# A change to a kernel

A Trainium2 kernel in raw Bass. Each change is traced through the code before it is run; then its result is given, and at the end why.

## The inputs

From the reference program:

~~~python
D_MODEL = 1024
BATCH = 1
SEQ = 256
DEPTH = 1
D_MIX = D_MODEL
D_A = D_MIX // 2
D_B = D_MIX - D_A
A_GROUPS = 8
A_GROUP_DIM = D_A // A_GROUPS
CHUNK = 128
B_HEADS = 8
HEAD_DIM = D_B // B_HEADS
DILATED_BRANCHES = ((128, 1), (512, 4), (2048, 16))
ROPE_THETA = 10000.0
D_IN = 2 * D_A + 3 * D_B
N_KEYS = 128
N_EXPERTS = N_KEYS * N_KEYS
PEER_HEADS = 8
PEER_TOPK = 16
D_KEY = 256
PEER_TOKEN_BLOCK = 128
EPS = 1e-6
DEPTH_2 = 2
CHUNK_2 = 64
QBLOCK = 128
HEAD_DIM_2 = 64
HEADS_A = 8
HEADS_B = 8
WIDTH_A = HEADS_A * HEAD_DIM_2
WIDTH_B = HEADS_B * HEAD_DIM_2
D_MIX_2 = WIDTH_A + WIDTH_B
IDX_HEADS = 8
IDX_DIM = 64
TOPK_MAX = 256
N_BUCKETS = 32
MAX_DISTANCE = 128
ALPHA = (2.0 * DEPTH_2) ** 0.25
DN_BETA = (8.0 * DEPTH_2) ** -0.25
LN_EPS = 1e-5
SPLIT_SIZES = (WIDTH_A, WIDTH_A, WIDTH_A, WIDTH_A,
               WIDTH_B, WIDTH_B, WIDTH_B, WIDTH_B,
               IDX_HEADS * IDX_DIM, IDX_DIM, IDX_HEADS)
N_IN = int(sum(SPLIT_SIZES))
def setup_inputs(seed=0):
    out = dict(first_inputs(seed))
    for name, value in second_inputs(seed + 1).items():
        if name != "x":
            out[name + "_2"] = value
    return out
def setup_inputs(seed=0):
    import zlib
    import numpy as np
    out = dict(_drawn_inputs(seed))
    spreads = {}
    factors = {'ln_v_g': 3.63,
     'ln_v_b': 3.498,
     'b_spatial': 3.227,
     'out_norm_a_g': 3.397,
     'out_norm_b_g': 3.49,
     'norm2_g': 3.085,
     'final_norm_g': 2.819,
     'rel_bias_2': 6.848}
    for name, (base, spread) in spreads.items():
        noise = np.random.default_rng([zlib.crc32(name.encode()), seed]).standard_normal(out[name].shape)
        drawn = base * np.exp(spread * noise) if base else spread * noise
        out[name] = __import__('jax').numpy.asarray(drawn.astype(out[name].dtype))
    for name, factor in factors.items():
        out[name] = (out[name] * factor).astype(out[name].dtype)
    return out
~~~

## The kernel

This version passes the check below. Parts that the changes do not touch are left out, as marked.

~~~python
import math
from contextlib import ExitStack
import numpy as np
import concourse.bass as bass
from concourse import mybir
F32 = mybir.dt.float32
F32R = mybir.dt.float32r
U32 = mybir.dt.uint32
ALU = mybir.AluOpType
ACT = mybir.ActivationFunctionType
AX = mybir.AxisListType
P = 128
T = 256
NB = T // P
D = 1024
KC = D // P
HD = 64
NH = 8
NK = 128
TOPK = 16
LAYERS = 2
EPS = 1e-6
LN_EPS = 1e-5
SCALE = HD ** -0.5
ALPHA = (2.0 * LAYERS) ** 0.25
BIG = 1e30
GONE = 3e38
SLOTS = 3
UNIT = 1024
U_AHEAD = 66
BEFORE_PICKS = U_AHEAD - 2 * SLOTS
QUADS = T // 4
AMID = NK - U_AHEAD
FIRST_AMID = QUADS - AMID
DOWN_TURNS = 20
IDX_TOPK = 64
N_PICK = IDX_TOPK // 8
BUCKETS = 32
SPAN = 2 * T
TABLE = NH * SPAN
def constants():
# ... lines 42 to 46 left out
    cos, sin = np.cos(ang), np.sin(ang)
# ... lines 48 to 53 left out
    parts["iota"] = np.tile(np.arange(P), (P, 1))
# ... lines 55 to 65 left out
    hot = np.zeros((P, SPAN))
# ... lines 67 to 75 left out
EARLY = 2 * NB * HD + NB * T + SPAN
U_IN = 0
U_OUT = U_IN + 20
U_QUERY = U_OUT + 8
U_PEER1 = U_QUERY + 16
U_AMID = U_PEER1 + U_AHEAD
U_DOWN = U_PEER1 + NK
U_LAYER = U_DOWN + NK
UNITS_PER_LAYER = 9 * 4 + 1 + 8
U_KI = [U_LAYER + layer * UNITS_PER_LAYER + 4 for layer in range(LAYERS)]
TURN_AT = 6 * DOWN_TURNS + 2
FIRST_CHUNKS = [4, 5, 6, 7, 0, 1, 2, 3]
G_OUT, G_QUERY, G_LAYER, G_PER_LAYER = 5, 7, 11, 12
FIRST_GROUPS = ["q", "k", "v", "v_a", "u_a"]
FIRST_COLUMNS = (2, 3, 4, 1, 0)
def first_plan():
    before = {3: [("relative", 0)], 10: [("turned", 0)], 11: [("scores", 0)], 13: [("scores", 1), ("exps", 0)],
              15: [("probs", 0), ("exps", 1)], 16: [("values", 0), ("moments_v", 0)],
              17: [("probs", 1), ("root_v", 0), ("center_v", 0)], 18: [("values", 1), ("scale_v", 0)]}
    steps = []
    for n in range(4 * len(FIRST_GROUPS)):
        steps += before.get(n, []) + [("unit", n)]
        if n % 4 == 3:
            steps.append(("out", n // 4))
    return steps
OUT_ORDER = [(0, 2), (0, 3), (1, 2), (1, 3), (0, 0), (0, 1), (1, 0), (1, 1)]
OUT_WHOLE = len(OUT_ORDER) - SLOTS
LAYER_OUT = [(0, 0), (0, 1), (1, 0), (1, 1), (0, 2), (0, 3), (1, 2), (1, 3)]
LAST_UNIT = 36
LAYER_GROUPS = ["qI", "kI", "qA", "kA", "qB", "kB", "vB", "vA", "gA", "gB"]
def layer_plan():
    before = {6: [("turn_w", 0)], 7: [("index", 0), ("top", 0)], 9: [("index", 1)], 10: [("bias", 0)],
              14: [("stick_z", 0)], 15: [("stick_z", 1)], 16: [("top", 1), ("stick_exp", 0)], 17: [("stick_exp", 1)],
              18: [("stick_ln", 0)], 19: [("stick_ln", 1)],
              20: [("stick_sp", 0), ("stick_sp", 1)], 21: [("tail", 0)], 22: [("tail", 1)],
              23: [("tail_exp", 0), ("scores", 0)], 24: [("tail_exp", 1)], 25: [("exps", 0)],
              27: [("probs", 0), ("bias", 1)], 28: [("values", 0)], 29: [("scores", 1)],
# ... lines 113 to 117 left out
            n += 1
        steps.append(("out", j))
    return steps + [("gate_b", 0)]
def finished_before(quad):
    return max(0, quad - FIRST_AMID - 1)
def units_through(g):
    if g < G_OUT:
        return U_IN + 4 * (g + 1)
    if g < G_QUERY:
        return U_OUT + 4 * (g - G_OUT + 1)
    if g < G_LAYER:
        return U_QUERY + 4 * (g - G_QUERY + 1)
    layer, j = divmod(g - G_LAYER, G_PER_LAYER)
    return U_LAYER + layer * UNITS_PER_LAYER + (4 if j == 0 else 4 * j + 1)
def seat(h):
    return (h % 2) * (NH // 2) + h // 2
def program(nc, x, consts, cols, rows, wsT, bsT, skT, w_in, w_out, w_query, exp_u, exp_v, w2, w2_ki, w2_wi, w_out2,
            lng2, rel_bias, scratch, skewed, x_kept, out):
    where, _ = constants()
    with ExitStack() as ctx:
        sb = lambda name, shape, dt=F32: ctx.enter_context(nc.sbuf_tensor(name, shape, dt))
        psum = lambda name, shape: ctx.enter_context(nc.psum_tensor(name, shape, F32))
        sem = lambda name: ctx.enter_context(nc.semaphore(name))
        def home(first):
            n = (first - (nc.sbuf_base + 31) // 32 * 32) % 512
            if n:
                sb(f"gap{nc.sbuf_base}", [P, n // 4])
        H = sb("H", [P, NK, T])
# ... lines 146 to 149 left out
        def const(name):
            first, n = where[name]
            return cst_early[:, first:first + n] if first < EARLY else cst[:, first - EARLY:first - EARLY + n]
        ident, iota, suffix, ones = const("ident"), const("iota"), const("suffix"), const("ones")
        cos = const("cos").rearrange("p (b c) -> p b c", b=NB)
        sin = const("sin").rearrange("p (b c) -> p b c", b=NB)
        dilated = const("dilated").rearrange("p (b c) -> p b c", b=NB)
        admit = const("admit").rearrange("p (b c) -> p b c", b=NB)
        X = sb("X", [P, NB, D])
# ... lines 159 to 162 left out
        RB = sb("RB", [P, T])
        GF = sb("GF", [KC, P])
# ... lines 165 to 170 left out
        stat = sb("stat", [P, NB, 16])
# ... lines 172 to 175 left out
        PICKT = sb("PICKT", [P, 3, T])
# ... lines 177 to 180 left out
        WI = sb("WI", [P, NB, NH])
        zeros = sb("zeros", [P, P])
        primer = sb("primer", [P, 1])
        m8 = sb("m8", [P, 8])
        at = [0]
        def place(n):
            v = flat[:, at[0]:at[0] + n]
            at[0] += n
            assert at[0] <= NK * T
            return v
        XN = place(2048).rearrange("p (b d) -> p b d", b=NB)
        SM = place(2048).rearrange("p (h s) -> p h s", h=NH)
        PT = place(2048).rearrange("p (h k t) -> p h k t", h=NH, k=NB)
        MIX = place(2048).rearrange("p (b d) -> p b d", b=NB)
        shared_end = at[0]
        keysT = place(2 * NK).rearrange("p (a k) -> p a k", a=2)
        UA = place(1024).rearrange("p (b d) -> p b d", b=NB)
        VA = place(1024).rearrange("p (b d) -> p b d", b=NB)
        ATT = place(1024).rearrange("p (b d) -> p b d", b=NB)
        VV = place(1024).rearrange("p (b d) -> p b d", b=NB)
        QK = place(2048).rearrange("p (b d) -> p b d", b=NB)
        QKT = place(2048).rearrange("p (c t) -> p c t", c=KC)
        WST = place(1024).rearrange("p (g q) -> p g q", g=NH)
        LV = place(1024)
        LVG, LVB = LV[:, 0:512], LV[:, 512:1024]
        ROT = place(1024).rearrange("p (n d) -> p n d", n=2)
        relb = place(NH)
        relrow = place(SPAN)
        SM1 = place(2048).rearrange("p (h s) -> p h s", h=NH)
        assert at[0] <= 24576
        HOT = X[:, :, :].rearrange("p b (n e) -> p b n e", e=P)
        at[0] = U_AHEAD * T
        QT = place(4096).rearrange("p (n t) -> p n t", n=2 * NH)
        SS = place(4096).rearrange("p (b n k) -> p b n k", b=NB, n=2 * NH)
        WK = place(4096).rearrange("p (b n k) -> p b n k", b=NB, n=2 * NH)
        CAND = WK.rearrange("p b n k -> p (b n k)").rearrange("p (b h k) -> p b h k", b=NB, h=NH)
        V16 = place(512).rearrange("p (b n k) -> p b n k", b=NB, n=2 * NH)
        IX = place(512).bitcast(U32).rearrange("p (b n k) -> p b n k", b=NB, n=2 * NH)
        IXF = place(512).rearrange("p (b n k) -> p b n k", b=NB, n=2 * NH)
        SC = place(256).rearrange("p (b h k) -> p b h k", b=NB, h=NH)
        CI = place(256).bitcast(U32).rearrange("p (b h k) -> p b h k", b=NB, h=NH)
        CH = IX.rearrange("p b (a h) k -> p a b h k", a=2)
        PICK = place(768).rearrange("p (a b n) -> p a b n", a=3, b=NB)
        CWK = QT.rearrange("p n t -> p (n t)").rearrange("p (b h k) -> p b h k", b=NB, h=NH)
        at[0] = shared_end
        FT = [place(1024).rearrange("p (c t) -> p c t", c=4) for _ in range(5)]
        QIT, QAT, KAT, QBT, KBT = FT
        KW, KD = place(256), PICKT[:, 2, :]
        TM = [place(1024).rearrange("p (b d) -> p b d", b=NB) for _ in range(4)]
        VAT, GAT, VBT, GBT = TM
        Z = place(3072).rearrange("p (h q) -> p h q", h=NH)
        SP_ = place(3072).rearrange("p (h q) -> p h q", h=NH)
        EA = place(3072).rearrange("p (h q) -> p h q", h=NH)
        BT = place(3072).rearrange("p (h c) -> p h c", h=NH)
        BM = XN.rearrange("p b d -> p (b d)").rearrange("p (h s) -> p h s", h=NH)
        SCO = place(768).rearrange("p (n s) -> p n s", n=3)
        MASK = PICKT[:, 0:NB, :]
        FG = SM.rearrange("p h s -> p (h s)")[:, 0:D]
        LNW = place(2048)
        LNG, LNB = LNW[:, 0:D], LNW[:, D:2 * D]
        XTF = XN.rearrange("p b d -> p (b d)").rearrange("p (c t) -> p c t", c=KC)
        W4 = psum("W4", [P, 4, 512])
        A4 = psum("A4", [P, 4, 512])
        IOTA, TG = A4[:, 0, 0:P], A4[:, 2:4, 0:T]
        CF = W4[:, 3, :].rearrange("p (a b h k) -> p a b h k", a=2, b=NB, h=NH)
        EQ = A4[:, :, :].rearrange("p b n -> p (b n)").rearrange("p (h k j) -> p h k j", h=NH, k=TOPK)
        SECOND = A4[:, 0, 0:P].rearrange("p (h k) -> p h k", h=NH)
        W8 = W4[:, :, :].rearrange("p b (c t) -> p (b c) t", c=2)
        A8 = A4[:, :, :].rearrange("p b (c t) -> p (b c) t", c=2)
        const_in = sem("const_in")
        small_in = [sem(f"small_in{n}") for n in range(4)]
        slot_in = [sem(f"slot_in{n}") for n in range(SLOTS)]
        unit_used = sem("unit_used")
        rest_in = sem("rest_in")
        x1_in, iota_set = sem("x1_in"), sem("iota_set")
        amid_gelu, rest_gelu = sem("amid_gelu"), sem("rest_gelu")
        x_in, late_in, ln_in, bias_out, bias_in = sem("x_in"), sem("late_in"), sem("ln_in"), sem("bias_out"), sem("bias_in")
        wst_in = sem("wst_in")
        dve_step, act_step = sem("dve_step"), sem("act_step")
        sq_done, sqrt_done, rows_ready = sem("sq_done"), sem("sqrt_done"), sem("rows_ready")
        tr_done, tr_act, tr_dve = sem("tr_done"), sem("tr_act"), sem("tr_dve")
        grp_free = [sem("grp_free0"), sem("grp_free1")]
# ... lines 263 to 266 left out
        gmax_ready, gexp_done, pick_ready, pickT_done, pickT_ready = (sem(n) for n in (
            "gmax_ready", "gexp_done", "pick_ready", "pickT_done", "pickT_ready"))
        u_gelu = sem("u_gelu")
        hot_ready, gate_done, gate_act, gate_dve = sem("hot_ready"), sem("gate_done"), sem("gate_act"), sem("gate_dve")
        hot_act, hot_abs = sem("hot_act"), sem("hot_abs")
        col_done = sem("col_done")
        h_final, xt_done, xt_kept, v_done, v_back, end_gain = (sem(n) for n in (
            "h_final", "xt_done", "xt_kept", "v_done", "v_back", "end_gain"))
        r_ready, rb_done, rb_ready, x_back = sem("r_ready"), sem("rb_done"), sem("rb_ready"), sem("x_back")
        end_turned, end_kept = sem("end_turned"), sem("end_kept")
        rel_done, rel_out = sem("rel_done"), sem("rel_out")
        z_done, z_ready, z_ln, sp_ready, tail_done, tail_sub, stick_exp, stick_done = (sem(n) for n in (
# ... lines 279 to 282 left out
        zero_ready, layer_x = sem("zero_ready"), sem("layer_x")
        kept, x_saved = sem("kept"), sem("x_saved")
        hi_done, lo_done, tr_lo = sem("hi_done"), sem("lo_done"), sem("tr_lo")
# ... lines 286 to 295 left out
            def load(src):
                u = unit[0]
                if u >= SLOTS:
                    sp.wait_ge(lo_done, u - SLOTS + 1)
                sp.dma_start(ring[:, u % SLOTS, :], src).then_inc(slot_in[u % SLOTS], 16)
                unit[0] += 1
# ... lines 302 to 349 left out
            def split_low(u):
                slot = u % SLOTS
                pool.wait_ge(hi_done, u + 1)
                pool.tensor_tensor(ringl[:, slot, :], ring[:, slot, :], ringh[:, slot, :].bitcast(F32), ALU.subtract)\
                    .then_inc(lo_done, 1)
# ... lines 355 to 397 left out
        def _(pe):
            unit = [0]
            grp = [0]
            def used(ins):
                ins.then_inc(unit_used, 1)
                unit[0] += 1
            def arrived():
                u = unit[0]
                pe.wait_ge(lo_done, u + 1)
                return ringh[:, u % SLOTS, :], ringl[:, u % SLOTS, :]
            def product(dst, stationary, moving, start, stop):
                passes = ((0, 0), (0, 1), (1, 0))
                for n, (a, b) in enumerate(passes):
                    last = pe.matmul(dst, stationary[a], moving[b], start=start and n == 0, stop=stop and n == 2,
                                     skip_group_check=True)
                return last
            def begin_group():
                g = grp[0]
                if g >= 2:
                    pe.wait_ge(grp_free[g % 2], 2 * (g // 2))
                return 2 * (g % 2)
            def end_group():
                grp[0] += 1
# ... lines 421 to 453 left out
            def group_rows(n=None):
                b0 = begin_group()
                for j in range(4):
                    if n is not None:
                        split_chunks(n, j)
                    unit_rows(b0, j)
                end_group()
            def group_cols(n=None):
                b0 = begin_group()
                for j in range(4):
                    if n is not None:
                        split_chunks(n, j)
                    unit_cols(b0, j)
                end_group()
            def transpose_pass(src, ready, before):
                for tb in range(NB):
                    pe.wait_ge(ready, before + tb + 1)
                    for c in range(KC):
                        last = pe.transpose(W8[:, c, tb * P:(tb + 1) * P], src[:, tb, c * P:(c + 1) * P], ident)
                        if tb == NB - 1 and c % 2:
                            last.then_inc(tr_done, 1)
            def split_chunks(n, j):
                pe.wait_ge(tr_lo, 4 * n + j + 1)
            pe.wait_ge(const_in, 16)
            transpose_pass(XN, rows_ready, 0)
            for step, arg in first_plan():
                if step == "unit":
                    if arg == 4:
# ... lines 482 to 489 left out
                elif step == "relative":
                    pe.wait_ge(small_in[0], 16)
                    pe.wait_ge(late_in, 32)
                    pe.matmul(A4[0:NH, 3, :], relb[0:BUCKETS, :], const("bucket")[0:BUCKETS, :], start=True, stop=True)\
                        .then_inc(rel_done, 1)
                elif step == "turned":
                    split_chunks(0, 3)
                    transpose_pass(QK, rows_ready, NB)
                elif step == "scores":
                    if arg:
                        pe.wait_ge(sco_read, arg)
# ... lines 501 to 527 left out
            def turn_half(half, ready, before):
                for tb in range(NB):
                    pe.wait_ge(ready, before + tb + 1)
                    for c in range(4 * half, 4 * half + 4):
                        last = pe.transpose(W8[:, c, tb * P:(tb + 1) * P], MIX[:, tb, c * P:(c + 1) * P], ident)
                        if tb == NB - 1 and c % 2:
                            last.then_inc(tr_done, 1)
            def rows_part(u, b0, j, tb, first, final):
# ... lines 536 to 538 left out
                for kk in range(2):
# ... lines 540 to 542 left out
                    pe.matmul(A4[:, b0 + tb, :], XTl[:, k, t], wh[:, kk, :], start=False, stop=False, skip_group_check=True)
                pe.wait_ge(lo_done, u + 1)
                for kk in range(2):
                    last = pe.matmul(A4[:, b0 + tb, :], XTh[:, 2 * j + kk, t], wl[:, kk, :], start=False,
                                     stop=final and kk == 1, skip_group_check=True)
                return last
            turn_half(1, rows_ready, 2 * NB)
            pe.wait_ge(wst_in, 32)
            pe.wait_ge(att_out, NB)
            pe.wait_ge(vn_ready, NB)
# ... lines 553 to 572 left out
                    elif j == 1:
                        last.then_inc(tb_done, 1)
            grp[0] = G_QUERY
            transpose_pass(XN, rows_ready, 3 * NB)
            for g in range(4):
                group_cols(None if g else 2)
            pe.wait_ge(rest_in, 16)
# ... lines 580 to 588 left out
            def up_part(slot, dst, chunks):
                for k in chunks:
                    f = slice(k * P, (k + 1) * P)
                    last = product(dst, (ringh[:, slot, f], ringl[:, slot, f]), (XTh[:, k, :], XTl[:, k, :]),
                                   k == 0, k == KC - 1)
                return last
            def up(slot, bank):
                up_part(slot, W4[:, bank, 0:T], range(KC)).then_inc(unit_used, 1)
            def down(slot, part, first=False, final=False):
                for m in range(KC):
                    f = slice(m * P, (m + 1) * P)
                    if first and m == 4:
                        pe.wait_ge(col_done, AMID)
                    last = product(A8[:, m, :], (ringh[:, slot, f], ringl[:, slot, f]), (Hh[:, part, :], Hl[:, part, :]),
                                   first and m % 2 == 0, final and m % 2 == 1)
                last.then_inc(unit_used, 1)
            def ahead(i, s):
                pe.wait_ge(lo_done, SLOTS * i + (U_PEER1 + s + 1))
                pe.wait_ge(u_gelu, SLOTS * i + (s + 1))
                up((U_PEER1 + s) % SLOTS, s)
            with pe.Fori(0, U_AHEAD // SLOTS - 1) as i:
                for s in range(SLOTS):
                    ahead(i, s)
            pe.wait_ge(pick_ready, NB)
            for a in range(3):
                for tb in range(NB):
                    last = pe.transpose(A8[:, a, tb * P:(tb + 1) * P], PICK[:, a, tb, :], ident)
            last.then_inc(pickT_done, 1)
            for s in range(SLOTS):
                ahead(U_AHEAD // SLOTS - 1, s)
            pe.wait_ge(u_gelu, SLOTS + U_AHEAD)
            pe.wait_ge(pickT_ready, 1)
            for q in range(QUADS):
                pe.wait_ge(hot_ready, q + 1)
                pe.wait_ge(hot_act, q + 1)
                pe.wait_ge(gate_act, q + 1)
                pe.wait_ge(gate_dve, q + 1)
                for n in range(4):
                    last = pe.matmul(W4[:, q % 2, n * NK:(n + 1) * NK], HOT[:, 0, 4 * (q % 2) + n, :],
                                     HOT[:, 1, 4 * (q % 2) + n, :], start=True, stop=True)
                last.then_inc(gate_done, 1)
                if q >= FIRST_AMID:
                    j = q - FIRST_AMID
                    pe.wait_ge(lo_done, U_AMID + j + 1)
                    if j >= 2:
                        pe.wait_ge(amid_gelu, j - 1)
                    up((U_AMID + j) % SLOTS, 2 + j % 2)
            pe.wait_ge(lo_done, U_DOWN + 1)
            pe.wait_ge(hl_done, 1)
            pe.wait_ge(end_gain, 16)
            pe.transpose(W4[:, 0, 0:KC], GF[:], ident[0:KC, 0:KC]).then_inc(end_turned, 1)
            down(U_DOWN % SLOTS, 0, first=True)
            pe.wait_ge(lo_done, U_DOWN + 2)
# ... lines 642 to 664 left out
                def product_out(name):
                    g = g0 + LAYER_GROUPS.index(name)
                    pe.wait_ge(grp_free[g % 2], 2 * (g // 2 + 1))
# ... lines 668 to 811 left out
        def _(act):
            steps = [0]
            squares = [0]
            def step(ins):
                ins.then_inc(act_step, 1)
                steps[0] += 1
                act.wait_ge(act_step, steps[0])
            def rms(tb, src, junk, width, slot):
                step(act.activation(junk, src, ACT.Square, accum_out=stat[:, tb, slot:slot + 1]))
                step(act.activation(stat[:, tb, slot + 1:slot + 2], stat[:, tb, slot:slot + 1], ACT.Copy,
                                    scale=1.0 / width, bias=EPS))
                act.activation(stat[:, tb, slot + 2:slot + 3], stat[:, tb, slot + 1:slot + 2], ACT.Sqrt)\
                    .then_inc(sqrt_done, 1)
            split = [0]
            def split_high(end):
                for u in range(split[0], end):
                    act.wait_ge(slot_in[u % SLOTS], 16 * (u // SLOTS + 1))
                    if u >= SLOTS:
                        act.wait_ge(unit_used, u - SLOTS + 1)
                    if u in U_KI:
                        act.wait_ge(late_in, 32)
                        raw = ring[:, u % SLOTS, :].rearrange("p (k n) -> p k n", k=KC)
                        act.activation(raw[:, :, HD:HD + NH], w_idx[:, U_KI.index(u), :, :], ACT.Copy).then_inc(wi_set, 1)
                        act.wait_ge(wi_set, U_KI.index(u) + 1)
                    act.activation(ringh[:, u % SLOTS, :], ring[:, u % SLOTS, :], ACT.Copy).then_inc(hi_done, 1)
                split[0] = end
            def group_done(g):
                split_high(units_through(g) + 2)
                act.wait_ge(unit_used, units_through(g))
            def transposed_high(n, g, chunks=range(KC), seen=0):
                for at, c in enumerate(chunks, seen):
                    act.wait_ge(tr_done, KC // 2 * n + at // 2 + 1)
                    scale = 1.0 if g is None else gain[:, g, c:c + 1]
                    act.activation(XTh[:, c, :], W8[:, c, :], ACT.Copy, scale=scale).then_inc(tr_act, 1)
            act.dma_start(X[:, 1, :], x[0, P:T, :]).then_inc(x1_in, 16)
            act.wait_ge(zero_ready, 1)
            step(act.activation(primer[:, 0:1], zeros[:, 0:1], ACT.Sqrt))
            for tb in range(NB):
                act.wait_ge((x_in, x1_in)[tb], 16)
                rms(tb, X[:, tb, :], XN[:, tb, :], D, 0)
            split_high(1)
            act.wait_ge(small_in[1], 16)
            transposed_high(0, 0)
            for step_name, arg in first_plan():
                if step_name == "unit":
                    split_high(U_IN + arg + SLOTS)
                elif step_name == "relative":
                    act.wait_ge(rel_done, 1)
                    act.activation(relrow[0:NH, :], A4[0:NH, 3, :], ACT.Copy).then_inc(rel_out, 1)
                elif step_name == "out" and FIRST_GROUPS[arg] not in "qk":
                    if FIRST_GROUPS[arg] == "u_a":
                        step(act.activation(primer[:, 0:1], zeros[:, 0:1], ACT.Gelu_apprx_tanh))
                        transposed_high(2, 2, range(4, KC))
                    dst, f = {"v": (VV, ACT.Copy), "v_a": (VA, ACT.Gelu_apprx_tanh), "u_a": (UA, ACT.Gelu_apprx_tanh)}[
                        FIRST_GROUPS[arg]]
                    act.wait_ge(unit_used, units_through(arg))
                    for tb in range(NB):
                        act.activation(dst[:, tb, :], A4[:, 2 * (arg % 2) + tb, :], f).then_inc(grp_free[arg % 2], 1)
                elif step_name == "turned":
                    for b in range(2):
                        act.wait_ge(tr_done, 4 + b + 1)
                        act.activation(QKT[:, 2 * b:2 * b + 2, :], W8[:, 2 * b:2 * b + 2, :], ACT.Copy).then_inc(tr_act, 1)
                elif step_name == "exps":
                    act.wait_ge(att_max, arg + 1)
# ... lines 876 to 924 left out
            for tb in range(NB):
                act.wait_ge(keys_done, tb + 1)
                act.activation(SS[:, tb, 0:8, :].rearrange("p n k -> p (n k)"),
                               (W4, A4)[tb][:, 0:2, :].rearrange("p a b -> p (a b)"), ACT.Copy).then_inc(keys_act, 1)
            act.nop().then_inc(u_gelu, SLOTS)
            step(act.activation(primer[:, 0:1], zeros[:, 0:1], ACT.Gelu_apprx_tanh))
            def ahead(i, s):
                slot = (U_PEER1 + s) % SLOTS
                act.wait_ge(unit_used, SLOTS * i + (U_PEER1 + s + 1))
                act.wait_ge(slot_in[slot], 16 * i + 16 * ((U_PEER1 + s) // SLOTS + 2))
                act.activation(ringh[:, slot, :], ring[:, slot, :], ACT.Copy).then_inc(hi_done, 1)
                act.activation(H[:, bass.ds(SLOTS * i + s, 1), :].rearrange("p a t -> p (a t)"), W4[:, s, 0:T],
                               ACT.Gelu_apprx_tanh).then_inc(u_gelu, 1)
            with act.Fori(0, BEFORE_PICKS // SLOTS) as i:
                for s in range(SLOTS):
                    ahead(i, s)
            for tb in range(NB):
                act.wait_ge(gmax_ready, tb + 1)
                act.activation(PICK[:, 2, tb, :], PICK[:, 2, tb, :], ACT.Exp).then_inc(gexp_done, 1)
            for s in range(SLOTS):
                ahead(BEFORE_PICKS // SLOTS, s)
            act.wait_ge(pickT_done, 1)
            act.activation(PICKT[:].rearrange("p a t -> p (a t)"), A8[:, 0:3, :].rearrange("p a t -> p (a t)"), ACT.Copy)\
                .then_inc(pickT_ready, 1)
            act.wait_ge(rest_in, 16)
            act.wait_ge(pickT_ready, 1)
            act.activation(IOTA, iota, ACT.Copy).then_inc(iota_set, 1)
            def last_hot(quad):
                hot, tt = HOT[:, 1, 4 * (quad % 2) + 3, :], 4 * quad + 3
                act.activation(hot, iota, ACT.Abs, scale=-1.0, bias=PICKT[:, 1, tt:tt + 1]).then_inc(hot_abs, 1)
                act.wait_ge(hot_abs, quad + 1)
                act.activation(hot, hot, ACT.Relu, scale=-1.0, bias=1.0).then_inc(hot_act, 1)
            def copy_gates(quad):
                c = U_AHEAD + finished_before(quad)
                act.wait_ge(gate_dve, quad + 3)
                act.activation(H[:, c:NK, 4 * quad:4 * quad + 4],
                               W4[:, quad % 2, :].rearrange("p (t e) -> p e t", t=4)[:, c:NK, :],
                               ACT.Copy).then_inc(gate_act, 1)
            act.nop().then_inc(gate_act, 2)
            act.wait_ge(x_saved, 16)
            def column_high(col, part):
                act.wait_ge(h_final, col + 1)
                act.activation(Hh[:, part, :], H[:, bass.ds(col, 1), :].rearrange("p a t -> p (a t)"), ACT.Copy)\
                    .then_inc(hh_done, 1)
            def next_high(unit, slot_count, slot):
                act.wait_ge(unit_used, unit)
                act.wait_ge(slot_in[slot], slot_count)
                act.activation(ringh[:, slot, :], ring[:, slot, :], ACT.Copy).then_inc(hi_done, 1)
            ahead(BEFORE_PICKS // SLOTS + 1, 0)
            last_hot(0)
            ahead(BEFORE_PICKS // SLOTS + 1, 1)
            last_hot(1)
            ahead(BEFORE_PICKS // SLOTS + 1, 2)
            for q in range(QUADS):
                act.wait_ge(gate_done, q + 1)
                if q + 2 < QUADS:
                    last_hot(q + 2)
                copy_gates(q)
                if q == QUADS - 1:
                    column_high(0, 0)
                    column_high(1, 1)
                if q >= FIRST_AMID:
                    j = q - FIRST_AMID
                    gated = 4 * min(FIRST_AMID + j + 2, QUADS)
                    act.wait_ge(unit_used, U_AMID + j + 1)
                    if j >= 2:
                        act.wait_ge(col_done, j - 1)
# ... lines 992 to 1105 left out
        def _(dve):
            steps = [0]
            roots = [0]
            def step(ins):
                ins.then_inc(dve_step, 1)
                steps[0] += 1
                dve.wait_ge(dve_step, steps[0])
            def inverse_root(tb, slot):
                roots[0] += 1
                dve.wait_ge(sqrt_done, roots[0])
                step(dve.reciprocal(stat[:, tb, slot + 3:slot + 4], stat[:, tb, slot + 2:slot + 3]))
                return stat[:, tb, slot + 3:slot + 4]
            def transposed_low(n, g, chunks=range(KC)):
                for at, c in enumerate(chunks):
                    dve.wait_ge(tr_act, high_seen[0] + 2 * (at // 2) + 2)
                    scale = 1.0 if g is None else gain[:, g, c:c + 1]
                    ins = dve.scalar_tensor_tensor(out=XTl[:, c, :], in0=W8[:, c, :], scalar=scale,
                                                   in1=XTh[:, c, :].bitcast(F32), op0=ALU.mult, op1=ALU.subtract)
                    if c % 2:
                        ins.then_inc(tr_lo, 1)
                high_seen[0] += len(chunks)
            high_seen = [0]
            for tb in range(NB):
                r = inverse_root(tb, 0)
                dve.tensor_scalar(XN[:, tb, :], X[:, tb, :], r, None, ALU.mult).then_inc(rows_ready, 1)
            dve.wait_ge(small_in[1], 16)
            transposed_low(0, 0)
            for step_name, arg in first_plan():
                if step_name == "out" and FIRST_GROUPS[arg] in "qk":
                    dve.wait_ge(small_in[0], 16)
                    dve.wait_ge(unit_used, units_through(arg))
                    for tb in range(NB):
                        src = A4[:, 2 * (arg % 2) + tb, :].rearrange("p (h e c) -> p h e c", h=NH, e=2)
# ... lines 1139 to 1291 left out
                step(dve.reciprocal(gs[:, tb, 1, :], gs[:, tb, 0, :]))
                dve.tensor_tensor(gk, gk, gs[:, tb, 1, :].unsqueeze(2).broadcast_to([P, NH, TOPK]), ALU.mult)\
                    .then_inc(pick_ready, 1)
            dve.wait_ge(pickT_ready, 1)
            dve.nop().then_inc(gate_dve, 2)
            def hots(quad):
                first, s = 4 * quad, quad % 2
                for n in range(4):
                    tt = slice(first + n, first + n + 1)
                    dve.tensor_scalar(HOT[:, 0, 4 * s + n, :], IOTA, PICKT[:, 0, tt], PICKT[:, 2, tt],
                                      ALU.is_equal, ALU.mult)
                dve.tensor_tensor(HOT[:, 1, 4 * s:4 * s + 3, :], IOTA.unsqueeze(1).broadcast_to([P, 3, P]),
                                  PICKT[:, 1, first:first + 3].unsqueeze(2).broadcast_to([P, 3, P]), ALU.is_equal)\
                    .then_inc(hot_ready, 1)
            def apply_gates(quad):
                c = U_AHEAD + finished_before(quad)
                if c > U_AHEAD:
                    dve.wait_ge(col_done, c - U_AHEAD)
                h = H[:, 0:c, 4 * quad:4 * quad + 4]
                dve.tensor_tensor(h, W4[:, quad % 2, :].rearrange("p (t e) -> p e t", t=4)[:, 0:c, :], h, ALU.mult)\
                    .then_inc(gate_dve, 1)
            def finish_amid(j):
                col, gated = U_AHEAD + j, 4 * min(FIRST_AMID + j + 2, QUADS)
                dve.wait_ge(amid_gelu, j + 1)
                if gated < T:
                    dve.wait_ge(rest_gelu, j + 1)
                dve.wait_ge(gate_act, 2 + gated // 4)
                dve.tensor_tensor(H[:, col, 0:gated], TG[:, j % 2, 0:gated], H[:, col, 0:gated], ALU.mult)\
                    .then_inc(col_done, 1)
# ... lines 1321 to 1323 left out
            hots(1)
            dve.wait_ge(u_gelu, SLOTS + U_AHEAD)
            for q in range(QUADS):
                dve.wait_ge(gate_done, q + 1)
                apply_gates(q)
                if q + 2 < QUADS:
                    hots(q + 2)
                if q > FIRST_AMID:
                    finish_amid(q - FIRST_AMID - 1)
            def next_low(unit, slot):
                dve.wait_ge(hi_done, unit)
                dve.tensor_tensor(ringl[:, slot, :], ring[:, slot, :], ringh[:, slot, :].bitcast(F32), ALU.subtract)\
                    .then_inc(lo_done, 1)
            def column_low(col, part):
                dve.wait_ge(hh_done, col + 1)
                dve.tensor_tensor(Hl[:, part, :], H[:, bass.ds(col, 1), :].rearrange("p a t -> p (a t)"),
                                  Hh[:, part, :].bitcast(F32), ALU.subtract).then_inc(hl_done, 1)
# ... lines 1341 to 1362 left out
            def first_low(chunks):
                for at, c in enumerate(chunks):
                    dve.wait_ge(tr_act, high_seen[0] + at + 1)
                    ins = dve.scalar_tensor_tensor(out=XTl[:, c, :], in0=XTF[:, c, :], scalar=gain[:, 3, c:c + 1],
                                                   in1=XTh[:, c, :].bitcast(F32), op0=ALU.mult, op1=ALU.subtract)
                    if c % 2:
                        ins.then_inc(tr_lo, 1)
                high_seen[0] += len(chunks)
# ... lines 1371 to 1497 left out
                def add_half(tb, half):
                    g = g0 + 10 + half
                    c = slice(half * 512, (half + 1) * 512)
                    dve.scalar_tensor_tensor(out=X[:, tb, c], in0=X[:, tb, c], scalar=ALPHA,
                                             in1=A4[:, 2 * (g % 2) + tb, :], op0=ALU.mult, op1=ALU.add)\
                        .then_inc(grp_free[g % 2], 1)
                def moments(tb, half):
                    g = g0 + 10 + half
                    dve.wait_ge(grp_free[g % 2], 2 * (g // 2) + tb + 1)
                    return dve.bn_stats(bn[:, tb, half, :], X[:, tb, half * 512:(half + 1) * 512])
# ... lines 1508 to 1527 left out
def _groups(w, n):
    return w.reshape(4, 2, P, n, 512).transpose(3, 0, 2, 1, 4).reshape(n, 4, P, UNIT)
def kernel(**inputs):
# ... lines 1531 to 1562 left out
    for name, v in host.items():
        arrays[name] = _np.ascontiguousarray(v)
        args[name] = nc.dram_tensor(name, v.shape, _mybir.dt.from_np(v.dtype), kind="ExternalInput").ap()
    scratch = nc.dram_tensor("scratch", (NH, SPAN), _mybir.dt.float32, kind="Internal").ap()
    skewed = nc.dram_tensor("skewed", (P, TABLE + 1), _mybir.dt.float32, kind="Internal").ap()
    x_kept = nc.dram_tensor("x_kept", (T, D), _mybir.dt.float32, kind="Internal").ap()
    out = nc.dram_tensor("out", (1, T, D), _mybir.dt.float32, kind="ExternalOutput").ap()
# ... lines 1570 to 1573 left out
~~~

## The check

Each version is built for the chip and then run in the instruction-level simulator with its race detector on. The run must end, and the outputs must be finite and agree with the reference within bounds. A version can fail by a data race, a semaphore race, a deadlock, NaN or inf, wrong values, a read of memory that it has not written, or a refusal by the build. The simulator fills memory that was never written with NaN and refuses most reads of bytes that still belong to an earlier tile. The race detector takes semaphore waits and drains, with what follows from them, as order. Queue order serves between TensorE's matmuls and transposes, except in the row-tile case below; on another engine it does not order a compute instruction's write after an earlier compute instruction's read, whatever the distance. It also counts as data races, when nothing orders them, two engines on one PSUM bank and 32-partition quadrant, reads included; two matmuls from different row tiles of one tiling mode into one bank and quadrant; and two Pool instructions in which different Q7 cores both read or both write the same 16 partitions, the cores being counted from each operand's start partition. A wait on an engine's compute instruction covers its earlier compute instructions. Most reads of SBUF or PSUM bytes last written under another tensor's name are refused, padding included.

## Change 1, to the kernel above

~~~diff
--- before.py
+++ after.py
@@ -5,6 +5,7 @@
 from concourse import mybir
 F32 = mybir.dt.float32
 F32R = mybir.dt.float32r
+BF16 = mybir.dt.bfloat16
 U32 = mybir.dt.uint32
 ALU = mybir.AluOpType
 ACT = mybir.ActivationFunctionType
@@ -28,11 +29,13 @@
 SLOTS = 3
 UNIT = 1024
 U_AHEAD = 66
+WARM = 11
 BEFORE_PICKS = U_AHEAD - 2 * SLOTS
 QUADS = T // 4
 AMID = NK - U_AHEAD
-FIRST_AMID = QUADS - AMID
+FIRST_AMID = 1
 DOWN_TURNS = 20
+GATE_PARTS = 3
 IDX_TOPK = 64
 N_PICK = IDX_TOPK // 8
 BUCKETS = 32
@@ -118,6 +121,11 @@
             n += 1
         steps.append(("out", j))
     return steps + [("gate_b", 0)]
+def amid_after(quad):
+    if quad == QUADS - 1:
+        return AMID - 1
+    j = quad - FIRST_AMID
+    return j if 0 <= j < AMID - 1 else None
 def finished_before(quad):
     return max(0, quad - FIRST_AMID - 1)
 def units_through(g):
@@ -182,6 +190,7 @@
         zeros = sb("zeros", [P, P])
         primer = sb("primer", [P, 1])
         m8 = sb("m8", [P, 8])
+        GP = sb("GP", [P, GATE_PARTS, T], BF16)
         at = [0]
         def place(n):
             v = flat[:, at[0]:at[0] + n]
@@ -208,7 +217,9 @@
         relrow = place(SPAN)
         SM1 = place(2048).rearrange("p (h s) -> p h s", h=NH)
         assert at[0] <= 24576
-        HOT = X[:, :, :].rearrange("p b (n e) -> p b n e", e=P)
+        halves = X[:, :, :].rearrange("p b d -> p (b d)").bitcast(BF16)
+        FIRST_HOT = halves[:, 0:2 * 4 * P].rearrange("p (s n e) -> p s n e", s=2, n=4)
+        GATED_HOT = halves[:, 2 * 4 * P:4 * 4 * P * 2].rearrange("p (s n a e) -> p s n a e", s=2, n=4, a=GATE_PARTS)
         at[0] = U_AHEAD * T
         QT = place(4096).rearrange("p (n t) -> p n t", n=2 * NH)
         SS = place(4096).rearrange("p (b n k) -> p b n k", b=NB, n=2 * NH)
@@ -272,6 +283,7 @@
         col_done = sem("col_done")
         h_final, xt_done, xt_kept, v_done, v_back, end_gain = (sem(n) for n in (
             "h_final", "xt_done", "xt_kept", "v_done", "v_back", "end_gain"))
+        r1_ready = sem("r1_ready")
         r_ready, rb_done, rb_ready, x_back = sem("r_ready"), sem("rb_done"), sem("rb_ready"), sem("x_back")
         end_turned, end_kept = sem("end_turned"), sem("end_kept")
         rel_done, rel_out = sem("rel_done"), sem("rel_out")
@@ -474,8 +486,17 @@
                             last.then_inc(tr_done, 1)
             def split_chunks(n, j):
                 pe.wait_ge(tr_lo, 4 * n + j + 1)
+            pe.wait_ge(zero_ready, 1)
+            for n in range(WARM):
+                pe.matmul(A4[:, 3, 0:P], zeros[:], zeros[:], start=True, stop=True)
             pe.wait_ge(const_in, 16)
-            transpose_pass(XN, rows_ready, 0)
+            pe.wait_ge(x_in, 16)
+            pe.wait_ge(x1_in, 16)
+            for c in range(KC):
+                for tb in range(NB):
+                    last = pe.transpose(W8[:, c, tb * P:(tb + 1) * P], X[:, tb, c * P:(c + 1) * P], ident)
+                if c % 2:
+                    last.then_inc(tr_done, 1)
             for step, arg in first_plan():
                 if step == "unit":
                     if arg == 4:
@@ -494,7 +515,7 @@
                         .then_inc(rel_done, 1)
                 elif step == "turned":
                     split_chunks(0, 3)
-                    transpose_pass(QK, rows_ready, NB)
+                    transpose_pass(QK, rows_ready, 0)
                 elif step == "scores":
                     if arg:
                         pe.wait_ge(sco_read, arg)
@@ -546,7 +567,7 @@
                     last = pe.matmul(A4[:, b0 + tb, :], XTh[:, 2 * j + kk, t], wl[:, kk, :], start=False,
                                      stop=final and kk == 1, skip_group_check=True)
                 return last
-            turn_half(1, rows_ready, 2 * NB)
+            turn_half(1, rows_ready, NB)
             pe.wait_ge(wst_in, 32)
             pe.wait_ge(att_out, NB)
             pe.wait_ge(vn_ready, NB)
@@ -573,7 +594,7 @@
                     elif j == 1:
                         last.then_inc(tb_done, 1)
             grp[0] = G_QUERY
-            transpose_pass(XN, rows_ready, 3 * NB)
+            transpose_pass(XN, rows_ready, 2 * NB)
             for g in range(4):
                 group_cols(None if g else 2)
             pe.wait_ge(rest_in, 16)
@@ -602,13 +623,19 @@
                     last = product(A8[:, m, :], (ringh[:, slot, f], ringl[:, slot, f]), (Hh[:, part, :], Hl[:, part, :]),
                                    first and m % 2 == 0, final and m % 2 == 1)
                 last.then_inc(unit_used, 1)
-            def ahead(i, s):
-                pe.wait_ge(lo_done, SLOTS * i + (U_PEER1 + s + 1))
-                pe.wait_ge(u_gelu, SLOTS * i + (s + 1))
+            def ahead(i, s, first=0):
+                pe.wait_ge(lo_done, SLOTS * i + (U_PEER1 + SLOTS * first + s + 1))
+                pe.wait_ge(u_gelu, SLOTS * i + (SLOTS * first + s + 1))
                 up((U_PEER1 + s) % SLOTS, s)
-            with pe.Fori(0, U_AHEAD // SLOTS - 1) as i:
+            pe.wait_ge(end_gain, 16)
+            pe.wait_ge(lo_done, U_PEER1 + 1)
+            pe.wait_ge(u_gelu, 1)
+            pe.transpose(W4[:, 0, 0:KC], GF[:], ident[0:KC, 0:KC])
+            for s in range(SLOTS):
+                ahead(0, s)
+            with pe.Fori(0, U_AHEAD // SLOTS - 2) as i:
                 for s in range(SLOTS):
-                    ahead(i, s)
+                    ahead(i, s, 1)
             pe.wait_ge(pick_ready, NB)
             for a in range(3):
                 for tb in range(NB):
@@ -616,19 +643,23 @@
             last.then_inc(pickT_done, 1)
             for s in range(SLOTS):
                 ahead(U_AHEAD // SLOTS - 1, s)
-            pe.wait_ge(u_gelu, SLOTS + U_AHEAD)
             pe.wait_ge(pickT_ready, 1)
             for q in range(QUADS):
+                if q < 2:
+                    pe.wait_ge(u_gelu, SLOTS + U_AHEAD - 2 + q)
                 pe.wait_ge(hot_ready, q + 1)
                 pe.wait_ge(hot_act, q + 1)
                 pe.wait_ge(gate_act, q + 1)
                 pe.wait_ge(gate_dve, q + 1)
                 for n in range(4):
-                    last = pe.matmul(W4[:, q % 2, n * NK:(n + 1) * NK], HOT[:, 0, 4 * (q % 2) + n, :],
-                                     HOT[:, 1, 4 * (q % 2) + n, :], start=True, stop=True)
+                    for a in range(GATE_PARTS):
+                        last = pe.matmul(W4[:, q % 2, n * NK:(n + 1) * NK], FIRST_HOT[:, q % 2, n, :],
+                                         GATED_HOT[:, q % 2, n, a, :], start=a == 0, stop=a == GATE_PARTS - 1)
                 last.then_inc(gate_done, 1)
-                if q >= FIRST_AMID:
-                    j = q - FIRST_AMID
+                j = amid_after(q)
+                if j is not None:
+                    if j == 0:
+                        pe.wait_ge(u_gelu, SLOTS + U_AHEAD)
                     pe.wait_ge(lo_done, U_AMID + j + 1)
                     if j >= 2:
                         pe.wait_ge(amid_gelu, j - 1)
@@ -846,12 +877,14 @@
             act.dma_start(X[:, 1, :], x[0, P:T, :]).then_inc(x1_in, 16)
             act.wait_ge(zero_ready, 1)
             step(act.activation(primer[:, 0:1], zeros[:, 0:1], ACT.Sqrt))
+            act.wait_ge(small_in[1], 16)
+            transposed_high(0, 0, range(2))
+            split_high(1)
+            transposed_high(0, 0, range(2, KC), 2)
+            split_high(SLOTS)
             for tb in range(NB):
                 act.wait_ge((x_in, x1_in)[tb], 16)
                 rms(tb, X[:, tb, :], XN[:, tb, :], D, 0)
-            split_high(1)
-            act.wait_ge(small_in[1], 16)
-            transposed_high(0, 0)
             for step_name, arg in first_plan():
                 if step_name == "unit":
                     split_high(U_IN + arg + SLOTS)
@@ -866,7 +899,9 @@
                         FIRST_GROUPS[arg]]
                     act.wait_ge(unit_used, units_through(arg))
                     for tb in range(NB):
-                        act.activation(dst[:, tb, :], A4[:, 2 * (arg % 2) + tb, :], f).then_inc(grp_free[arg % 2], 1)
+                        act.wait_ge(r1_ready, tb + 1)
+                        act.activation(dst[:, tb, :], A4[:, 2 * (arg % 2) + tb, :], f, scale=stat[:, tb, 3:4])\
+                            .then_inc(grp_free[arg % 2], 1)
                 elif step_name == "turned":
                     for b in range(2):
                         act.wait_ge(tr_done, 4 + b + 1)
@@ -928,13 +963,17 @@
                                (W4, A4)[tb][:, 0:2, :].rearrange("p a b -> p (a b)"), ACT.Copy).then_inc(keys_act, 1)
             act.nop().then_inc(u_gelu, SLOTS)
             step(act.activation(primer[:, 0:1], zeros[:, 0:1], ACT.Gelu_apprx_tanh))
-            def ahead(i, s):
+            def ahead_high(i, s):
                 slot = (U_PEER1 + s) % SLOTS
-                act.wait_ge(unit_used, SLOTS * i + (U_PEER1 + s + 1))
                 act.wait_ge(slot_in[slot], 16 * i + 16 * ((U_PEER1 + s) // SLOTS + 2))
                 act.activation(ringh[:, slot, :], ring[:, slot, :], ACT.Copy).then_inc(hi_done, 1)
+            def ahead_gelu(i, s):
                 act.activation(H[:, bass.ds(SLOTS * i + s, 1), :].rearrange("p a t -> p (a t)"), W4[:, s, 0:T],
                                ACT.Gelu_apprx_tanh).then_inc(u_gelu, 1)
+            def ahead(i, s):
+                act.wait_ge(unit_used, SLOTS * i + (U_PEER1 + s + 1))
+                ahead_high(i, s)
+                ahead_gelu(i, s)
             with act.Fori(0, BEFORE_PICKS // SLOTS) as i:
                 for s in range(SLOTS):
                     ahead(i, s)
@@ -944,14 +983,14 @@
             for s in range(SLOTS):
                 ahead(BEFORE_PICKS // SLOTS, s)
             act.wait_ge(pickT_done, 1)
-            act.activation(PICKT[:].rearrange("p a t -> p (a t)"), A8[:, 0:3, :].rearrange("p a t -> p (a t)"), ACT.Copy)\
+            act.activation(PICKT[:, 0:2, :].rearrange("p a t -> p (a t)"), A8[:, 0:2, :].rearrange("p a t -> p (a t)"), ACT.Copy)\
                 .then_inc(pickT_ready, 1)
             act.wait_ge(rest_in, 16)
             act.wait_ge(pickT_ready, 1)
             act.activation(IOTA, iota, ACT.Copy).then_inc(iota_set, 1)
             def last_hot(quad):
-                hot, tt = HOT[:, 1, 4 * (quad % 2) + 3, :], 4 * quad + 3
-                act.activation(hot, iota, ACT.Abs, scale=-1.0, bias=PICKT[:, 1, tt:tt + 1]).then_inc(hot_abs, 1)
+                hot, tt = FIRST_HOT[:, quad % 2, 3, :], 4 * quad + 3
+                act.activation(hot, iota, ACT.Abs, scale=-1.0, bias=PICKT[:, 0, tt:tt + 1]).then_inc(hot_abs, 1)
                 act.wait_ge(hot_abs, quad + 1)
                 act.activation(hot, hot, ACT.Relu, scale=-1.0, bias=1.0).then_inc(hot_act, 1)
             def copy_gates(quad):
@@ -974,7 +1013,9 @@
             last_hot(0)
             ahead(BEFORE_PICKS // SLOTS + 1, 1)
             last_hot(1)
-            ahead(BEFORE_PICKS // SLOTS + 1, 2)
+            act.wait_ge(unit_used, U_PEER1 + U_AHEAD)
+            ahead_gelu(BEFORE_PICKS // SLOTS + 1, 2)
+            ahead_high(BEFORE_PICKS // SLOTS + 1, 2)
             for q in range(QUADS):
                 act.wait_ge(gate_done, q + 1)
                 if q + 2 < QUADS:
@@ -983,8 +1024,8 @@
                 if q == QUADS - 1:
                     column_high(0, 0)
                     column_high(1, 1)
-                if q >= FIRST_AMID:
-                    j = q - FIRST_AMID
+                j = amid_after(q)
+                if j is not None:
                     gated = 4 * min(FIRST_AMID + j + 2, QUADS)
                     act.wait_ge(unit_used, U_AMID + j + 1)
                     if j >= 2:
@@ -1125,11 +1166,16 @@
                         ins.then_inc(tr_lo, 1)
                 high_seen[0] += len(chunks)
             high_seen = [0]
-            for tb in range(NB):
-                r = inverse_root(tb, 0)
-                dve.tensor_scalar(XN[:, tb, :], X[:, tb, :], r, None, ALU.mult).then_inc(rows_ready, 1)
             dve.wait_ge(small_in[1], 16)
             transposed_low(0, 0)
+            for tb in range(NB):
+                r = inverse_root(tb, 0)
+                dve.nop().then_inc(r1_ready, 1)
+            dve.wait_ge(small_in[0], 16)
+            for tb in range(NB):
+                dve.tensor_scalar(cos[:, tb, :], cos[:, tb, :], stat[:, tb, 3:4], None, ALU.mult)
+                last = dve.tensor_scalar(sin[:, tb, :], sin[:, tb, :], stat[:, tb, 3:4], None, ALU.mult)
+            step(last)
             for step_name, arg in first_plan():
                 if step_name == "out" and FIRST_GROUPS[arg] in "qk":
                     dve.wait_ge(small_in[0], 16)
@@ -1292,16 +1338,23 @@
                 step(dve.reciprocal(gs[:, tb, 1, :], gs[:, tb, 0, :]))
                 dve.tensor_tensor(gk, gk, gs[:, tb, 1, :].unsqueeze(2).broadcast_to([P, NH, TOPK]), ALU.mult)\
                     .then_inc(pick_ready, 1)
+            dve.wait_ge(pickT_done, 1)
+            for a in range(GATE_PARTS):
+                step(dve.tensor_copy(GP[:, a, :], A8[:, 2, :]))
+                if a + 1 < GATE_PARTS:
+                    step(dve.tensor_tensor(A8[:, 2, :], A8[:, 2, :], GP[:, a, :], ALU.subtract))
             dve.wait_ge(pickT_ready, 1)
             dve.nop().then_inc(gate_dve, 2)
             def hots(quad):
                 first, s = 4 * quad, quad % 2
                 for n in range(4):
                     tt = slice(first + n, first + n + 1)
-                    dve.tensor_scalar(HOT[:, 0, 4 * s + n, :], IOTA, PICKT[:, 0, tt], PICKT[:, 2, tt],
-                                      ALU.is_equal, ALU.mult)
-                dve.tensor_tensor(HOT[:, 1, 4 * s:4 * s + 3, :], IOTA.unsqueeze(1).broadcast_to([P, 3, P]),
-                                  PICKT[:, 1, first:first + 3].unsqueeze(2).broadcast_to([P, 3, P]), ALU.is_equal)\
+                    dve.scalar_tensor_tensor(out=GATED_HOT[:, s, n, :, :],
+                                             in0=IOTA.unsqueeze(1).broadcast_to([P, GATE_PARTS, P]), scalar=PICKT[:, 1, tt],
+                                             in1=GP[:, :, tt].broadcast_to([P, GATE_PARTS, P]),
+                                             op0=ALU.is_equal, op1=ALU.mult)
+                dve.tensor_tensor(FIRST_HOT[:, s, 0:3, :], IOTA.unsqueeze(1).broadcast_to([P, 3, P]),
+                                  PICKT[:, 0, first:first + 3].unsqueeze(2).broadcast_to([P, 3, P]), ALU.is_equal)\
                     .then_inc(hot_ready, 1)
             def apply_gates(quad):
                 c = U_AHEAD + finished_before(quad)
@@ -1328,7 +1381,7 @@
                 apply_gates(q)
                 if q + 2 < QUADS:
                     hots(q + 2)
-                if q > FIRST_AMID:
+                if FIRST_AMID < q < QUADS - 1:
                     finish_amid(q - FIRST_AMID - 1)
             def next_low(unit, slot):
                 dve.wait_ge(hi_done, unit)
~~~

### Trace

1. Inventory, in diff order.
 - Constants: BF16, WARM=11, GATE_PARTS=3; FIRST_AMID goes from 64-62=2 to 1.
 - `amid_after(quad)` is new. GP is a new [P,3,256] bf16 tensor.
 - HOT is replaced by bf16 views FIRST_HOT and GATED_HOT of X. `r1_ready` is new.
 - PE: 11 warm matmuls into A4 bank 3, transposes of raw X into W8, and rows_ready bases each lowered by NB.
 - PE: a transpose of GF into W4 bank 0 with no increment, the first `ahead` group peeled, gates as three bf16 matmuls, and u_gelu waits split.
 - ACT: transposed_high before rms, evacuations scaled by `stat[:, tb, 3:4]`, PICKT copy cut to two planes, `ahead` split.
 - DVE: transposed_low first, cos and sin scaled, GP made from A8[:,2], new `hots`, finish_amid bounds changed.

2. Startup. PE waits `zero_ready`, on which ACT also waits before reading zeros. The warm products go to A4 bank 3, whose next writer is PE again ("relative" or the k group), and ACT reads only after rel_done. X is covered by x_in and x1_in at 16. Transposes run c outer, tb inner, and tr_done rises after c=1,3,5,7, hence four times as before. ACT waits 1 for c=0,1, then with `seen=2` waits 2,2,3,3,4,4. Chunk c lies in bank c//2, so ACT reads bank 0 only after PE has left it. DVE waits tr_act 2,4,6,8, so both ACT reads of a bank are over before DVE touches it. No bank is shared at once.

3. Does the new order on ACT and DVE form a cycle? ACT does transposed_high, split_high(3), rms. Units 0..2 need only slot_in. DVE does transposed_low (needs tr_act), then inverse_root (needs sqrt_done, given by rms), then r1_ready. ACT first asks for r1_ready at "v", later on its queue. No cycle. The reciprocal is in `step`, which waits before the nop raises r1_ready.

4. Values. XT now holds x·gain without the row factor r. v, v_a and u_a get r through the activation scale before gelu; Copy with a [P,1] scale is a form already used in transposed_high. q and k get r through cos and sin, which are linear per token. `step(last)` waits on the last scaling, and a wait covers earlier DVE instructions, so the DVE reads follow. XN keeps squares only, and PE's first XN read is now at base 2*NB, after QK (0) and the half of MIX (NB). The increments dropped are exactly NB, matching all three shifts.

5. Could stat column 3 be rewritten before "u_a" (unit 19), for instance by root_v at 17? The lines for moments_v and root_v are left out, so their columns cannot be read. This stays a residual risk.

6. The GF transpose. It waits end_gain 16, lo_done U_PEER1+1 and u_gelu 1, then writes W4[:,0,0:8]; `ahead(0, 0)` overwrites the bank with a starting matmul in queue order from row 0. u_gelu reaches 3 by the nop behind ACT's key copies; W4 bank 0 is likely free of those. The issue line of the GF load is left out. If it stood behind the peer loads, this wait would hang; nothing printed says so. The peeled loop covers group 0, groups 1..20 (`Fori(0, 20)` with first=1) and 21, so lo_done targets run on unbroken.

7. Gate parts. After pickT_done, DVE copies and subtracts on A8[:,2], in A4 bank 1, while ACT copies A8[:,0:2], bank 0. The banks differ. Each step waits for the last. The subtract has one PSUM input and writes fp32 to PSUM, both legal. Three bf16 parts cover about 24 bits of the gate.

8. Views and operands. X gives 4096 bf16 per partition: FIRST_HOT 1024, GATED_HOT 2·4·3·128=3072, ending exactly at 4096. `hots` reads IOTA (PSUM), GP (SBUF) and a [P,1] scalar: one PSUM tensor, one SBUF tensor. ACT's Abs yields integers up to 127, exact in bf16, and Relu yields 0 or 1. ACT waits x_saved before writing X; DVE's wait before hots(0) is in left-out lines. Slots are reused only after gate_done q+1.

9. The matmul. Output [first key, second key] is as before, with the gate moved to the moving operand. For each n, a=0 starts and a=2 stops before the next n starts. The Trainium skill's PSUM page says a start clears the bits over the whole bank but not the data; the previous n is already complete, so its sums survive.

10. u_gelu waits. q=0 needs 67, that is 64 gelus, so column 63 has left bank 0. q=1 needs 68, so column 64 has left bank 1. Before j=0 writes bank 2, 69 is required, so column 65 is out. DVE waits 69 before its first apply_gates. On ACT, the split final `ahead` first waits unit_used U_PEER1+66, which frees both the bank and ringh's slot. PE can run q=0 meanwhile without circularity.

11. The amid columns. q=1..61 give j=0..60, q=62 none, q=63 gives 61: all 62 columns. finish_amid runs at q=2..62 for j=0..60; the previous bound also stopped at 60 (q=63), leaving 61 after the loop, in left-out lines. At q=2, j=0: gated=12, gate_act≥5, met by copy_gates(2), which itself waits apply_gates(2), already issued. Middle, q=30: j=28, gated=124, gate_act≥33, met by copy_gates(30). Last in loop, q=62: j=60, gated=252, gate_act≥65, met by copy_gates(62).

12. Is any quad of a column missed? Column j takes quads 0..j+2 in finish_amid and later ones by apply_gates, since finished_before(j+3)=j+1 includes it. Column 60 takes quad 63 in apply_gates(63), which waits col_done 61, given by finish_amid(60) at q=62. ACT at q=63 waits col_done 60, raised by DVE at 61. No cycle. rest_gelu is now asked at j=60 too; the ACT line raising it is left out, but its `gated` uses the same formula.

13. Space. GP adds 1536 bytes; the total cannot be formed because many allocations are left out.

14. Forecast. Printed orders, counts and banks all close. The riskiest new access is PE's early gate write into W4 banks 0 and 1, closed by `pe.wait_ge(u_gelu, SLOTS + U_AHEAD - 2 + q)`. Residual doubts are the unseen GF load position, the stat columns and SBUF space. A pass is the likelier result.

Verdict before the run: it passes the check (chance of passing: 75 in 100).

### Result

The version passed the check.

## Why change 1 passed

A near version failed with a data race:

~~~text
PsumBankConflict: PSUM bank conflict (core 0): DVE WRITE(W4) and the earlier PE WRITE(W4) both use PSUM bank 3, partitions 0-31, and nothing orders them: the earlier instruction is PE instruction #917 and engine DVE is only synchronized with PE instructions through #916.
Prior Instruction I-1817 :  PE Matmult wait:S[u_gelu]>=1 out=[dt.float32@W4_set+1536:[[2048, 128], [1, 8]]] in=[dt.float32@cst_set:[[1408, 8], [1, 8]], dt.float32@GF_set:[[128, 8], [1, 128]]] start_tensor_calc=True stop_tensor_calc=True is_transpose=True tile_size=(32, 128) tile_position=(0, 0) 
[cut]
~~~

From that version to this one:

~~~diff
--- before.py
+++ after.py
@@ -631,5 +631,5 @@
             pe.wait_ge(lo_done, U_PEER1 + 1)
             pe.wait_ge(u_gelu, 1)
-            pe.transpose(W4[:, 3, 0:KC], GF[:], ident[0:KC, 0:KC])
+            pe.transpose(W4[:, 0, 0:KC], GF[:], ident[0:KC, 0:KC])
             for s in range(SLOTS):
                 ahead(0, s)
~~~

The easiest place to break is the added `pe.transpose(W4[:, 0, 0:KC], GF[:], ident[0:KC, 0:KC])`. It increments nothing, so no engine can wait on it by its own count.

In bank 0 this is enough. The next printed PE write there is `ahead(0, 0)`, behind it on the same queue. ACT reads that bank through `W4[:, s, 0:T]` only after `act.wait_ge(unit_used, ...)`, which that later product raises. DVE's printed gate reads of banks 0 and 1 come far later, behind `gate_done`.

The near version differs only in aiming the transpose at `W4[:, 3, 0:KC]`. The message gives a DVE write to W4 bank 3 and PE instruction #917, with DVE synchronized only through #916. The DVE instruction is cut off. It is likely a write of `CF = W4[:, 3, :]`, scratch for the picks, whose lines are left out. The `up` products there use only banks 0 to 2, so bank 3 was free for DVE.

The deciding rule, stated in the check and in the Trainium skill's PSUM page, is that two engines on one bank and quadrant need an order, whatever the columns.

The waits on `u_gelu` for 1 to 3 rest on `act.nop().then_inc(u_gelu, SLOTS)`. That page says a trailing nop's increment is no completion signal; a chip was not run.

The trace in hindsight. The forecast was right. Step 6 decided it: it put the transpose in bank 0, ahead of `ahead(0, 0)` on PE's queue. It did not mention `CF` in bank 3, the likely occupant that the near version hit, and step 14 ranked the gate writes as riskier. The recounts hold: groups 1 to 20, waits of 67, 68 and 69, `gate_act` 5, 33 and 65, and 1536 bytes for GP.

Step 6 did not show what frees bank 0 of ACT's key copies. The nop's increment does not show it: the Trainium skill denies it as completion, and no printed wait of ACT stands between the copies and the nop. The pass settles, for the simulator, the doubts that rested on left-out lines: the GF load's place, the stat columns, `rest_gelu`, DVE's wait before `hots(0)` and the space.

To carry over. When an extra TensorE write without an increment is added for its side effect, list every view of its PSUM bank, scratch aliases included, and put it in a bank whose next user is a later TensorE write that other engines already wait on.
